# A change to a kernel

A Trainium2 kernel in raw Bass. Each change is traced through the code before it is run; then its result is given, and at the end why.

## The inputs

From the reference program:

~~~python
D_MODEL = 1024
BATCH = 1
SEQ = 512
DEPTH = 2
GRID_W = 64
Q_BLOCK = 128
ROPE_THETA = 10000.0
EPS = 1e-6
GQA_HEADS = 8
GQA_KV_HEADS = 2
GQA_GROUP = GQA_HEADS // GQA_KV_HEADS
GQA_HEAD_DIM = 64
GQA_WIDTH = GQA_HEADS * GQA_HEAD_DIM
GQA_KV_WIDTH = GQA_KV_HEADS * GQA_HEAD_DIM
MLA_HEADS = 8
MLA_Q_RANK = 256
MLA_KV_RANK = 128
MLA_NOPE_DIM = 64
MLA_ROPE_DIM = 32
MLA_V_DIM = 64
MLA_QK_DIM = MLA_NOPE_DIM + MLA_ROPE_DIM
MLA_WIDTH = MLA_HEADS * MLA_V_DIM
MIX_WIDTH = GQA_WIDTH + MLA_WIDTH
IN_SIZES = (GQA_WIDTH, GQA_KV_WIDTH, GQA_KV_WIDTH, MLA_Q_RANK, MLA_KV_RANK + MLA_ROPE_DIM)
IN_WIDTH = sum(IN_SIZES)
IN_OFFSETS = tuple(int(v) for v in np.cumsum(IN_SIZES)[:-1])
MEM_TOKENS = 256
MEM_HEADS = 4
MEM_HEAD_DIM = 128
MEM_WIDTH = MEM_HEADS * MEM_HEAD_DIM
N_EXPERTS = 16
EXPERT_FF = 512
EC_CAPACITY_FACTOR = 2
CHUNK = 64
D_MIX = D_MODEL
A_WIDTH = D_MIX // 4
A_HEADS = 4
A_HEAD_DIM = A_WIDTH // A_HEADS
A_BLOCK = 128
POOL_WINDOWS = (2, 4, 8, 16)
def setup_inputs(seed=0):
    out = dict(first_inputs(seed))
    for name, value in second_inputs(seed + 1).items():
        if name != "x":
            out[name + "_2"] = value
    return out
def setup_inputs(seed=0):
    import zlib
    import numpy as np
    out = dict(_drawn_inputs(seed))
    spreads = {}
    factors = {'ln_mem': 7.04, 'ln_mem_kv': 4.555, 'a_vnorm_g_2': 4.468, 'conv_b_2': 2.714}
    for name, (base, spread) in spreads.items():
        noise = np.random.default_rng([zlib.crc32(name.encode()), seed]).standard_normal(out[name].shape)
        drawn = base * np.exp(spread * noise) if base else spread * noise
        out[name] = __import__('jax').numpy.asarray(drawn.astype(out[name].dtype))
    for name, factor in factors.items():
        out[name] = (out[name] * factor).astype(out[name].dtype)
    return out
~~~

## The kernel

This version passes the check below. Parts that the changes do not touch are left out, as marked.

~~~python
from contextlib import ExitStack
import concourse.bass as bass
from concourse import mybir
F32 = mybir.dt.float32
F32R = mybir.dt.float32r
ALU = mybir.AluOpType
ACT = mybir.ActivationFunctionType
AX = mybir.AxisListType
EPS = 1e-6
KB = 1024
NT = 4
D = 1024
# ... lines 13 to 19 stand in the diff
V2 = dict(norm1=(0, 8), a_vnorm=(8, 2), b_scale=(10, 2), c_norm=(12, 4), norm2=(16, 8),
          conv_w=(24, 132), conv_b=(156, 44))
# ... lines 22 to 27 left out
OX, OH, OA, OST, OWH, OWL, OT, OC = (k * KB for k in (0, 16, 48, 136, 160, 172, 184, 196))
# ... lines 29 to 31 left out
    def mark(self, *keys):
        self.n += self.step
        for k in keys:
            self.val[k] = self.n
        return self.sem, self.step
    def point(self, *key):
        self.val[key] = self.n
    def at(self, *key):
        assert not self.strict or key in self.val, key
        return self.sem, self.val.get(key, 0)
    def free(self, b, n):
        return self.sem, self.val.get(("free", b, n), 0)
# ... lines 44 to 46 left out
    def wait_ge(self, sem, value):
        if self.seen.get(id(sem), 0) < value:
            self.eng.wait_ge(sem, value)
            self.seen[id(sem)] = value
class Dry:
    def same(self, *a, **k):
# ... lines 53 to 59 stand in the diff
class Order:
    def __init__(self):
# ... lines 62 to 70 left out
    def do(self, *step):
        self.steps.append(step)
    def take(self):
        b = min((b for b in self.banks if not b["held"]), key=lambda b: b["since"])
        b["held"] = True
        b["n"] += 1
        return b["i"], b["n"] - 1
    def drop(self, u):
        b = self.banks[u[0]]
        assert b["held"] and b["n"] - 1 == u[1]
        self.turn += 1
        b["held"], b["since"] = False, self.turn
# ... lines 83 to 89 left out
    def load(self, after=None):
# ... lines 91 to 95 left out
    def do_split(self):
        i = self.split
        if i >= min(NCH, self.limit) or (i >= NW and i - NW not in self.rel):
            return False
        while self.loaded <= i:
            self.load()
        self.split += 1
        self.do("whi", i)
        if self.held is None:
            self.do("wlo", i)
        else:
            self.held.append(i)
        self.load()
        return True
# ... lines 110 to 129 left out
    def tm(self, src, K, ntile, out, before={}):
# ... lines 131 to 148 left out
    def om(self, src, K, h, out, before={}):
# ... lines 150 to 174 left out
    def scale(self, ns, between=lambda: None):
# ... lines 176 to 440 left out
    def moe(self, l):
        self.do("point", "moe", l)
        n = 192
        self.eload, self.ecur = NS, 0
        def used(i):
# ... lines 446 to 452 stand in the diff
            self.do("eload", l, i, ("start",))
        i, u = self.fm(("moe", l), None)
        assert self.split == self.cur == self.limit
        self.do("point", "router", l)
        u2 = self.take()
        self.do("nstat", 3 * l + 2, u2)
# ... lines 459 to 465 stand in the diff
        u = self.take()
# ... lines 467 to 487 stand in the diff
        self.drop(u)
        self.drop(u2)
# ... lines 490 to 512 stand in the diff
                    self.do("expert1", l, j, kc, o, u, a)
                    used(a)
                    used(a + 1)
            self.do("act", l, j, G, U)
            self.drop(G)
            self.drop(U)
        def tact(j):
            u = self.take()
            self.do("tact", l, j, u)
            self.drop(u)
        def down(j):
            Y = [self.take(), self.take()]
            for hs in (((0,), (1,)) if j == 7 else ((0, 1),)):
                for k in range(4):
                    a = self.ecur + 2 * k
                    self.do("expert2", l, j, k, hs, Y, a)
                    if 1 in hs:
                        used(a)
                        used(a + 1)
                for h in hs:
                    self.do("yout", l, j, h, Y[h])
                    self.drop(Y[h])
            self.ecur += 8
        def scatter(j):
            for f in range(8):
                u = self.take()
                self.do("scatter", l, j, f, u)
                self.do("add", ("e", l, j), f, u, ("scatter", l, j, f))
# ... lines 541 to 570 stand in the diff
        self.do("point", "mixer2", l)
        ns = 6 + 2 * l
# ... lines 573 to 577 left out
        def parts():
# ... lines 579 to 750 left out
        for _ in range(NSTAGE - 1):
# ... lines 752 to 774 left out
def f(ap):
    return ap.bitcast(F32)
class Layout:
    def __init__(self, nc, ps, dram):
        self.ps, self.dram = ps, dram
        n = [0]
        def at(name, off, shape, dt=F32):
            n[0] += 1
            return nc.alloc_sbuf_tensor_at(f"{name}_{n[0]}", shape, dt, offset=B0 + off)
        def A(name, off, shape, dt=F32):
            return at(name, OA + off, shape, dt)
        def T(name, off, shape, dt=F32):
            return at(name, OT + off, shape, dt)
# ... lines 788 to 795 left out
        oc = OC + 1408 + 6 * KB
        self.vecs = at("vecs", oc, [128, NV])
        oc += NV * 4 + (-NV * 4) % 32
        self.st = at("st", oc, [128, 256])
        oc += 1024
        self.lng = at("lng", oc, [128, 8])
# ... lines 802 to 807 stand in the diff
        self.nacc = T("nacc", 10 * KB, [128, 512])
        Rx, Rm = A("Rx", 52 * KB, [128, 512]), T("Rm", 4 * KB, [128, 512])
# ... lines 810 to 814 left out
        self.ident = c0[:, C_ID:C_ID + 128]
        self.RT = c0[:, C_RT:C_RT + 128]
        self.b64 = c0[:, C_B64:C_B64 + 2]
        self.one = c0[:, C_ONE:C_ONE + 1]
        self.iota = c0[:, C_IOTA:C_IOTA + 64]
# ... lines 820 to 857 left out
        self.Pr, self.PT = {"mix": Pr, "mem": mPr}, {"mix": PT, "mem": mPT}
        self.SelT = [A(f"SelT{i}", (16 + 2 * i) * KB, [128, 512], F32R) for i in range(2)]
# ... lines 860 to 879 stand in the diff
        self.mask = T("mask", 5 * KB, [128, 4, 16])
# ... lines 881 to 888 stand in the diff
        self.ps2 = [A(f"ps2{i}", 10 * KB + 2112 * i, [128, 528]) for i in range(2)]
# ... lines 890 to 922 left out
    def pair(self, kind, l, p, h):
# ... lines 924 to 930 left out
        j = 2 * (p - 4) + h
# ... lines 932 to 938 stand in the diff
        k, e = divmod(r - 16, 2)
# ... lines 940 to 944 left out
NHEAD = dict(mix=2, mem=1)
# ... lines 946 to 958 left out
def vec1(M, l, n, k=0):
    c = l * NV1 + V1[n][0] + k
    return M.vecs[:, c:c + 1]
def vec2(M, l, n, k=0):
# ... lines 963 to 969 left out
def pe_program(eng, S, M, steps):
    q, pe = Queue(eng), eng
    def claim(u):
        b, n = u
        if n:
            q.wait_ge(*S.act.free(b, n - 1))
            q.wait_ge(*S.dve.free(b, n - 1))
        return M.ps[b]
    def operand(src, k):
        s, l = src
        q.wait_ge(*S.act.at("hi", src, k))
        if s == "y" and k < 4:
            q.wait_ge(*S.pool.at("lo", src, k))
        else:
            q.wait_ge(*S.dve.at("lo", src, k))
        return M.acts[src][k]
    q.wait_ge(*S.c0.at("c0"))
    for name, *a in steps:
# ... lines 988 to 1030 left out
        elif name == "nstat":
# ... lines 1032 to 1034 left out
            parts = [M.nacc]
# ... lines 1036 to 1168 left out
        elif name == "scores":
# ... lines 1170 to 1173 left out
            terms, v, scale = M.pair(kind, l, p, h)
# ... lines 1175 to 1268 left out
        elif name == "count":
# ... lines 1270 to 1276 left out
            for m in range(1, NT):
                t = pe.matmul(o[:, 16 * m:64], M.ones[:, :], mask[:, 0:64 - 16 * m], start=False, stop=m == NT - 1,
# ... lines 1279 to 1290 stand in the diff
            for i in range(4):
# ... lines 1292 to 1324 stand in the diff
                claim(u)
            w = []
# ... lines 1327 to 1333 stand in the diff
                    r = slice(64 * e, 64 * e + 64)
                    t = pe.matmul(M.ps[u[0]][r, :], M.xin[:, j % 2, k, r], w[e][:, kk * 512:(kk + 1) * 512],
                                  start=k == 0, stop=k == 7)
            t.then_inc(*S.pe.mark(("e", l, c), ("e", l, c + 1), ("gu", l, j, half)))
        elif name == "tact":
            l, j, u = a
            o = claim(u)
            q.wait_ge(*S.dve.at("hact", l, j))
            for i in range(4):
                t = pe.transpose(o[:, i * 128:(i + 1) * 128], M.hact[:, i * 128:(i + 1) * 128], M.ident)
            t.then_inc(*S.pe.mark(("tact", l, j)))
        elif name == "expert2":
            l, j, k, hs, Y, c = a
            w = []
            for e in range(2):
                q.wait_ge(*S.slot[(c + e) % NS].at("e", l, c + e))
                w.append(M.slots[l][(c + e) % NS])
            q.wait_ge(*S.act.at("eT", l, j))
            for h in hs:
                if k == 0:
                    claim(Y[h])
                for e in range(2):
                    r = slice(64 * e, 64 * e + 64)
                    t = pe.matmul(M.ps[Y[h][0]][r, :], M.eT[:, k, r], w[e][:, h * 512:(h + 1) * 512],
                                  start=k == 0, stop=k == 3)
            t.then_inc(*S.pe.mark(("e", l, c), ("e", l, c + 1), ("down", l, j), *(("down", l, j, h) for h in hs)))
# ... lines 1360 to 1366 stand in the diff
            pe.matmul(o, M.Yh[j % 2][:, c], M.SelT[j % 3][:, :], start=True, stop=False)
            t = pe.matmul(o, M.Yl[j % 2][:, c], M.SelT[j % 3][:, :], start=False, stop=True)
            t.then_inc(*S.pe.mark(("scatter", l, j, i)))
# ... lines 1370 to 1442 left out
def act_program(eng, S, M, steps):
    q, ac = Queue(eng), eng
    def copy(o, i, *keys, f=ACT.Copy, **kw):
        return ac.activation(o, i, f, **kw).then_inc(*S.act.mark(*keys))
    for name, *a in steps:
        if name == "point":
            S.act.point("point", *a)
        elif name == "start":
            ac.dma_start(M.c0[:, :], M.dram["c0"]).then_inc(*S.c0.mark(("c0",)))
            ac.dma_start(M.vecs[:, :], M.dram["vecs"]).then_inc(*S.vec.mark(("vec",)))
# ... lines 1453 to 1467 left out
        elif name == "whi":
            i, = a
            q.wait_ge(*S.stage[i % NSTAGE].at("load", i))
# ... lines 1471 to 1477 stand in the diff
            N = ntile * 128
            q.wait_ge(*S.pe.at("point", "attended", l))
# ... lines 1480 to 1491 left out
        elif name == "xt":
            m, half, u = a
            q.wait_ge(*S.pe.at("xt", m, half))
# ... lines 1495 to 1548 left out
        elif name == "scores":
            kind, l, n, u = a
            i, r = divmod(n, NHEAD[kind] * NT)
            scale = M.pair(kind, l, SEQ[kind][i], r // NT)[2]
# ... lines 1553 to 1640 left out
        elif name == "exp":
            l, = a
# ... lines 1643 to 1675 stand in the diff
            if j:
                q.wait_ge(*S.pe.at("down", l, j - 1))
            copy(M.eT[:, :, :], M.ps[u[0]][:, :].rearrange("p (a s) -> p a s", a=4), ("eT", l, j), ("free",) + u)
        elif name == "yout":
            l, j, h, u = a
            q.wait_ge(*S.pe.at("down", l, j, h))
            q.wait_ge(*S.dve.at("gate", l, j))
# ... lines 1683 to 1689 stand in the diff
            all_before(q, S, "mixer2", l)
            copy(M.v[:, j, :], M.ps[u[0]][:, :], ("gelu_v", l, j), ("free",) + u, f=ACT.Gelu_apprx_tanh)
# ... lines 1692 to 1753 left out
        elif name == "conv":
# ... lines 1755 to 1762 left out
            copy(M.t3[s + c][:, :], M.ps[u[0]][:, :], ("conv", l, j, c), f=ACT.Identity, bias=vec2(M, l, "conv_b", t),
                 scale=vec2(M, l, "conv_w", 88 + t))
# ... lines 1765 to 1774 left out
def pool_program(eng, S, M, steps):
    q, gp = Queue(eng), eng
    def after_own():
        if S.pool.n:
            q.wait_ge(S.pool.sem, S.pool.n)
# ... lines 1780 to 1791 left out
    for name, *a in steps:
# ... lines 1793 to 1823 left out
        elif name == "head_rot":
# ... lines 1825 to 1830 left out
            gp.tensor_tensor(r, r, M.cosg[:, :], ALU.mult).then_inc(*S.pool.mark(("head_cos", l, tile)))
        elif name == "mk":
            l, p, u, i = a
            for h in (2 * p, 2 * p + 1):
# ... lines 1835 to 1838 left out
                gp.tensor_copy(M.mk[64:128, h, :], M.krope[64:128, :]).then_inc(*S.pool.mark(("mk", l, h)))
        elif name == "y":
            l, g, j, u = a
            if g == 0:
                q.wait_ge(*S.act.at("hi", ("y", l), j))
                after_own()
                gp.tensor_tensor(M.ygl[:, j, :], M.tmp[j % 2][:, :], f(M.ygh[:, j, :]), ALU.subtract).then_inc(
                    *S.pool.mark(("lo", ("y", l), j)))
        elif name == "mem_rows":
            l, = a
            for m in range(2):
# ... lines 1850 to 1852 left out
                gp.tensor_scalar(c, c, EPS, None, ALU.add).then_inc(*S.pool.mark())
                power(c, 1, ("mem_scale", l, m))
        elif name == "softmax0":
            l, u = a
# ... lines 1857 to 1862 stand in the diff
            for t in M.xb + M.ps2:
                after_own()
                gp.memset(t[:, 0:16], 0.0).then_inc(*S.pool.mark(("edges", l)))
            for s in S.sgu:
                q.wait_ge(*s.at("sgu", l))
            after_own()
            gp.memset(M.sg[64:128, :, 0:64], 0.0).then_inc(*S.pool.mark(("sg_zero", l)))
# ... lines 1870 to 1877 left out
def sp_program(eng, S, M, steps):
    q, sp = Queue(eng), eng
    for name, *a in steps:
        if name == "start":
            for m in range(NT):
                sp.dma_start(M.xn[:, m, :], M.dram["x"][m * 128:(m + 1) * 128, :]).then_inc(*S.x_in[m].mark(("x_in",)))
        elif name == "load":
            i, after = a
            if i >= NSTAGE:
                q.wait_ge(*S.whi.at("w", i - NSTAGE))
                q.wait_ge(*S.wlo.at("w", i - NSTAGE))
# ... lines 1889 to 1891 left out
        elif name == "start2":
            for i, t in enumerate((M.cosg, M.sing, M.mcs)):
                sp.dma_start(t[:, :], M.dram["rope1"][i]).then_inc(*S.rope.mark(("rope", 0)))
# ... lines 1895 to 1897 left out
        elif name == "mem_load":
            l, = a
            all_before(q, S, "attended", l)
            for m in range(2):
                sp.dma_start(M.mx[:, m, :], M.dram["mem"][m * 128:(m + 1) * 128, :]).then_inc(
                    *S.mem_in[m].mark(("mem", l)))
        elif name == "early":
            l, = a
            all_before(q, S, "memory", l)
            for i in (0, 1, 2, 9, 10, 11, 12):
                sp.dma_start(M.slots[l][i][:, :], M.expert(l, i)).then_inc(*S.slot[i].mark(("e", l, i)))
        elif name == "eload":
# ... lines 1910 to 1917 left out
            elif after[0] == "router":
                q.wait_ge(*S.pe.at("point", "router", l))
            elif after[0] == "turned":
# ... lines 1921 to 1927 stand in the diff
            for i, t in enumerate((M.cosg, M.sing)):
                sp.dma_start(t[:, :], M.dram[("rope1", "rope2")[l]][i]).then_inc(*S.rope.mark(("rope", l + 1)))
        elif name == "m2_load":
# ... lines 1931 to 1933 left out
            sp.dma_start(M.sg[:, :, :], s[l, :, 0:512].rearrange("p (h t) -> p h t", h=4)).then_inc(
                *S.sgu[0].mark(("sgu", l)))
            sp.dma_start(M.bias[:, :, :], s[l, :, 512:768].rearrange("p (h t) -> p h t", h=2)).then_inc(
                *S.sgu[1].mark(("sgu", l)))
            sp.dma_start(M.bw[:, :, :], s[l, :, 768:1024].rearrange("p (h t) -> p h t", h=2)).then_inc(
                *S.sgu[2].mark(("sgu", l)))
            sp.dma_start(M.icnt[:, :, :], M.dram["pool"][:, 0:1024].rearrange("p (h t) -> p h t", h=2)).then_inc(
                *S.pool_in[0].mark(("pool", l)))
            sp.dma_start(M.B64[:, :], M.dram["pool"][:, 1024:1152]).then_inc(*S.pool_in[1].mark(("pool", l)))
            sp.dma_start(M.dt[:, :, :], M.dram["dtab"]).then_inc(*S.dtab.mark(("dtab", l)))
        elif name == "fg_load":
            q.wait_ge(*S.act.at("hi", ("inner", 1), 21))
            q.wait_ge(*S.dve.at("lo", ("inner", 1), 21))
            sp.dma_start(M.fg[:, :], M.dram["fing"][1]).then_inc(*S.fing.mark(("fing", 1)))
        elif name == "final":
            m, = a
            q.wait_ge(*S.dve.at("final", m))
            sp.dma_start(M.dram["out"][m * 128:(m + 1) * 128, :], M.xn[:, m, :]).then_inc(*S.out[m].mark(("out",)))
# ... lines 1952 to 1954 left out
def dve_program(eng, S, M, steps):
    q, ve = Queue(eng), eng
    def tt(o, a, b, op, *keys):
        ve.tensor_tensor(o, a, b, op).then_inc(*S.dve.mark(*keys))
    def stt(o, a, s, b, op0, op1, *keys):
        ve.scalar_tensor_tensor(out=o, in0=a, scalar=s, in1=b, op0=op0, op1=op1).then_inc(*S.dve.mark(*keys))
    def ts(o, a, s1, op0, *keys, s2=None, op1=None):
        if op1 is None:
            ve.tensor_scalar(o, a, s1, None, op0).then_inc(*S.dve.mark(*keys))
        else:
            ve.tensor_scalar(o, a, s1, s2, op0, op1).then_inc(*S.dve.mark(*keys))
    def after_own():
        q.wait_ge(S.dve.sem, S.dve.n)
# ... lines 1968 to 1986 left out
    for name, *a in steps:
# ... lines 1988 to 2023 left out
        elif name == "nrows":
# ... lines 2025 to 2029 left out
            for part, c in ((0, 8), (1, 0)) if ns == 6 else ((0, 0),):
                r = M.nacc if part else M.nrow
                ve.tensor_copy(r[:, :].rearrange("p (a f) -> p a f", a=NT),
                               M.st[:, c:c + NT].unsqueeze(2).to_broadcast([128, NT, 128])).then_inc(
                    *S.dve.mark(("nrows", ns, part)))
        elif name == "lng":
            q.wait_ge(*S.fing.at("fing", 0))
# ... lines 2037 to 2039 left out
            ve.memset(M.lng2[:, :, 0], 1.0).then_inc(*S.dve.mark(("lng",)))
        elif name == "wlo":
            i, = a
            q.wait_ge(*S.whi.at("w", i))
            q.wait_ge(*S.stage[i % NSTAGE].at("load", i))
# ... lines 2045 to 2051 stand in the diff
            (s, l), us, ntile, k0 = a
            N = ntile * 128
            for k, u in enumerate(us, k0):
# ... lines 2055 to 2088 left out
        elif name == "oscale":
# ... lines 2090 to 2092 left out
            ts(M.st[:, 16 + 4 * g:20 + 4 * g], M.ps[u[0]][:, 0:4], 1.0 / 512, ALU.mult, ("oscale", l, g), ("free",) + u,
               s2=EPS, op1=ALU.add)
# ... lines 2095 to 2167 left out
        elif name == "scores":
            kind, l, n, u = a
            c = 64 + 4 * (n % 8)
            scale = M.pair(kind, l, SEQ[kind][n // (NHEAD[kind] * NT)], 0)[2]
# ... lines 2172 to 2202 left out
        elif name == "y":
# ... lines 2204 to 2226 left out
            if g == 1:
                q.wait_ge(*S.act.at("hi", ("y", l), i))
                tt(M.y1l[:, j, :], M.tmp[j % 2][:, :], f(M.y1h[:, j, :]), ALU.subtract, ("lo", ("y", l), i))
        elif name == "mem_rows":
            l, = a
# ... lines 2232 to 2237 stand in the diff
            q.wait_ge(*S.pe.at("lg_turn", l))
            all_before(q, S, "moe", l)
            ve.tensor_reduce(M.st[:, 16:20], v, AX.X, ALU.max).then_inc(*S.dve.mark())
            after_own()
# ... lines 2242 to 2245 left out
            ve.tensor_tensor_scan(M.upto[:, :], M.one.to_broadcast([128, 128]), M.ident, 0.0, ALU.mult, ALU.add).then_inc(
                *S.dve.mark(("upto", l)))
        elif name == "softmax1":
            l, u = a
            q.wait_ge(*S.act.at("exp", l))
            ve.tensor_reduce(M.st[:, 20:24], M.lg[:, :, :], AX.X, ALU.add).then_inc(*S.dve.mark())
            after_own()
            ve.reciprocal(M.st[:, 24:28], M.st[:, 20:24]).then_inc(*S.dve.mark())
            after_own()
            tt(M.aff[:, :, :], M.lg[:, :, :], M.st[:, 24:28].unsqueeze(2).to_broadcast([128, 4, 16]), ALU.mult, ("aff", l))
        elif name == "topk":
# ... lines 2257 to 2260 left out
            for r in range(8):
                after_own()
                ve.max(M.m8[:, :], w).then_inc(*S.dve.mark())
                after_own()
                ve.match_replace(M.work[:, :], M.m8[:, :], w, -1.0).then_inc(
# ... lines 2266 to 2273 left out
            tt(M.posT[:, :, :], M.ps[u[0]][:, 0:64].rearrange("p (m e) -> p m e", m=4), M.mask[:, :, :], ALU.mult,
               ("posT", l), ("free",) + u)
# ... lines 2276 to 2288 stand in the diff
            aff = M.aff[:, :, :].rearrange("p m (j e) -> p (m j) e", e=2)
            rs = M.st[:, 0:4].unsqueeze(2).to_broadcast([128, 4, 8])
# ... lines 2291 to 2315 stand in the diff
            stt(M.th[:, :], M.th[:, :], 1.0, M.ps[G[0]][:, :], ALU.add, ALU.mult, ("free",) + G)
            after_own()
# ... lines 2318 to 2333 stand in the diff
            q.wait_ge(*S.pe.at("g_stat", l))
            ts(M.st[:, 16:20], M.ps[u[0]][:, 0:4], 1.0 / 256, ALU.mult, ("g_stat", l), ("free",) + u, s2=EPS, op1=ALU.add)
# ... lines 2336 to 2340 left out
        elif name == "g_mix":
            l, j, u = a
            q.wait_ge(*S.pe.at("g_mix", l, j))
            q.wait_ge(*S.sgu[1].at("sgu", l))
# ... lines 2345 to 2347 left out
        elif name == "means":
            l, j = a
            X, w, c = M.xb[j], M.ps2[0], M.ps2[1]
# ... lines 2351 to 2353 left out
            q.wait_ge(*S.pool_in[0].at("pool", l))
# ... lines 2355 to 2445 left out
        elif name == "inner":
            l, j = a
            s = 3 * (j % 2)
            cg, cv, th = M.t3[s][:, :], M.t3[s + 1][:, :], M.t3[s + 2][:, :]
# ... lines 2450 to 2459 left out
        elif name == "final":
            m, = a
            q.wait_ge(*S.pool.at("scale", 10, m))
            q.wait_ge(*S.fing.at("fing", 1))
            q.wait_ge(*S.pe.at("point", "closing", m))
            stt(M.xn[:, m, :], M.xt[:, m, :], M.st[:, 8 + m:9 + m], M.fg[:, :], ALU.mult, ALU.mult, ("final", m))
def build(nc, x_in, mem_in, wpk, wg, wu, wd, vecs_in, c0_in, rope1_in, rope2_in, dtab_in, pool_in, sgu_in,
          fing_in, out):
    with ExitStack() as ctx:
        sems = []
        def signal(name, step=1):
            s = Signal(ctx.enter_context(nc.semaphore(name)), step)
            sems.append(s)
            return s
# ... lines 2474 to 2480 stand in the diff
            program(Dry(), S, M, steps)
        for s in sems:
# ... lines 2483 to 2485 left out
        def _(e):
            pe_program(e, S, M, steps)
        @block.scalar
        def _(e):
            act_program(e, S, M, steps)
        @block.vector
        def _(e):
            dve_program(e, S, M, steps)
        @block.gpsimd
        def _(e):
            pool_program(e, S, M, steps)
        @block.sync
        def _(e):
            sp_program(e, S, M, steps)
class Semaphores:
    def __init__(self, signal):
        self.pe, self.act, self.dve, self.pool = (signal(f"{e}_done") for e in ("pe", "act", "dve", "pool"))
        self.whi, self.wlo = signal("w_high"), signal("w_low")
        self.c0, self.vec = signal("const_in", 16), signal("vecs_in", 16)
        self.x_in = [signal(f"x_in{m}", 16) for m in range(NT)]
# ... lines 2506 to 2511 stand in the diff
        self.pool_in = [signal(f"pool_in{m}", 16) for m in range(2)]
def _consts(np):
# ... lines 2514 to 2527 left out
    def axial(rot):
        ad = rot // 2
        inv = (np.float32(10000.0) ** (-np.arange(0, ad, 2, dtype=np.float32) / np.float32(ad))).astype(np.float32)
        row, col = (t // 64).astype(np.float32), (t % 64).astype(np.float32)
# ... lines 2532 to 2542 left out
    rope2 = np.stack([np.tile(np.cos(a), (4, 1)), np.tile(np.sin(a), (4, 1))]).astype(np.float32)
    lg = np.log1p(-np.exp2(-5.0 - np.arange(8)))
    p, c = np.arange(128)[:, None], np.arange(512)[None, :]
    dtab = np.zeros((128, 8, 512), np.float32)
# ... lines 2547 to 2556 left out
def kernel(**inputs):
# ... lines 2558 to 2561 left out
    I = {k: np.asarray(v) for k, v in inputs.items()}
# ... lines 2563 to 2615 left out
    sgu = np.zeros((2, 128, 1024), np.float32)
# ... lines 2617 to 2624 left out
    c0, rope1, rope2, dtab, pool = _consts(np)
    fing = np.stack([np.broadcast_to(I[n], (128, 1024)) for n in ("ln_final", "final_g_2")])
# ... lines 2627 to 2638 left out
~~~

## The check

Each version is built for the chip and then run in the instruction-level simulator with its race detector on. The run must end, and the outputs must be finite and agree with the reference within bounds. A version can fail by a data race, a semaphore race, a deadlock, NaN or inf, wrong values, a read of memory that it has not written, or a refusal by the build. The simulator fills memory that was never written with NaN and refuses most reads of bytes that still belong to an earlier tile. The race detector takes semaphore waits and drains, with what follows from them, as order. Queue order serves between TensorE's matmuls and transposes, except in the row-tile case below; on another engine it does not order a compute instruction's write after an earlier compute instruction's read, whatever the distance. It also counts as data races, when nothing orders them, two engines on one PSUM bank and 32-partition quadrant, reads included; two matmuls from different row tiles of one tiling mode into one bank and quadrant; and two Pool instructions in which different Q7 cores both read or both write the same 16 partitions, the cores being counted from each operand's start partition. A wait on an engine's compute instruction covers its earlier compute instructions. Most reads of SBUF or PSUM bytes last written under another tensor's name are refused, padding included.

## Change 1, to the kernel above

~~~diff
--- before.py
+++ after.py
@@ -13,7 +13,8 @@
 NSTAGE = 6
 NW = 3
 LAG = 5
-NS = 27
+NS = 32
+NX = 3
 V1 = dict(ln_mix=(0, 8), ln_mem=(8, 8), ln_mem_kv=(16, 8), ln_ffn=(24, 8), qn=(32, 1), kn=(33, 1),
           mla_q=(34, 2), mla_kv=(36, 1), on=(37, 8))
 NV1 = 45
@@ -53,7 +54,7 @@
         return self
     matmul = transpose = activation = tensor_tensor = tensor_scalar = scalar_tensor_tensor = same
     tensor_copy = tensor_reduce = reciprocal = max = match_replace = tensor_tensor_scan = same
-    memset = dma_start = wait_ge = then_inc = same
+    memset = dma_start = indirect_dma_start = wait_ge = then_inc = same
 SEQ = dict(mix=(4, 0, 1, 2, 3, 5, 6, 7), mem=(0, 1, 2, 3))
 POS = {kind: {p: i for i, p in enumerate(seq)} for kind, seq in SEQ.items()}
 SQ_PAST = {0: 4, 5: 1, 6: 2, 7: 3}
@@ -446,7 +447,7 @@
             if self.eload < n:
                 self.do("eload", l, self.eload, ("chunk", i))
                 self.eload += 1
-            elif i < n - NS + NSTAGE:
+            elif 3 <= i % NS < 3 + NSTAGE:
                 self.limit = NCH
                 self.load(("echunk", l, i))
         for i in range(13, 17):
@@ -459,7 +460,7 @@
         self.drop(u2)
         for j in range(NSTAGE):
             self.do("eload", l, 3 + j, ("split", self.limit - NSTAGE + j))
-        for j in range(17, 19):
+        for j in range(17, 23):
             self.do("eload", l, j, ("router",))
         self.do("logits", l, u, i)
         self.drop(u)
@@ -467,21 +468,23 @@
         self.do("lg_turn", l, u)
         self.do("softmax0", l, u)
         self.drop(u)
-        parts = [(p, m, half) for m in range(NT) for p in range(2) for half in range(2)]
+        parts = [(m, half) for m in range(NT) for half in range(2)]
         def xtok(k):
-            for p, m, half in parts[:k]:
+            for m, half in parts[:k]:
                 u = self.take()
-                self.do("xtok", l, p, m, half, u)
+                self.do("xtok", l, m, half, u)
                 self.drop(u)
+                if half:
+                    self.do("xstore", l, m)
             del parts[:k]
         xtok(1)
         self.do("exp", l)
-        xtok(2)
+        xtok(1)
         u = self.take()
         self.do("softmax1", l, u)
         xtok(len(parts))
         self.do("point", "turned", l)
-        for j in range(19, NS):
+        for j in range(23, NS):
             self.do("eload", l, j, ("turned",))
         u2 = self.take()
         self.do("topk", l, u, u2)
@@ -490,23 +493,28 @@
         u2 = self.take()
         self.do("count", l, u2)
         self.drop(u2)
-        def gather(g):
-            for kc in range(4):
-                u = self.take()
-                self.do("gather", l, g, kc, u)
-                self.drop(u)
+        def choose(g):
+            self.do("select", l, g)
+            if g == 0:
+                self.do("affr", l)
             for j in (2 * g, 2 * g + 1):
                 u = self.take()
                 self.do("gate", l, j, u)
                 self.drop(u)
-        def turn_sel(j):
-            for i in (j, j + 1):
+                if j < NX:
+                    self.do("fetch", l, j)
+        def turn_x(j):
+            for h in range(2):
                 u = self.take()
-                self.do("selT", l, i, u)
+                self.do("xT", l, j, h, u)
                 self.drop(u)
+            if j + NX < 8:
+                self.do("fetch", l, j + NX)
         def gate_up(j):
             G, U = self.take(), self.take()
             for kc in range(4):
+                if kc == 3 and 0 < j:
+                    tact(j - 1)
                 for o, u in enumerate((G, U)):
                     a = self.ecur
                     self.ecur += 2
@@ -541,30 +549,30 @@
                 self.drop(u)
                 if j == 7:
                     self.prep(3 * l + 3, f)
-        self.do("select", l, 0)
-        self.do("affr", l)
-        gather(0)
+        choose(0)
+        choose(1)
+        turn_x(0)
         for j in range(8):
-            if j in (1, 3, 5):
-                self.do("select", l, (j + 1) // 2)
             gate_up(j)
-            if j in (1, 3, 5):
-                gather((j + 1) // 2)
-                tact(j)
-                scatter(j - 1)
-            elif j == 0:
-                turn_sel(0)
-                tact(0)
-            else:
-                scatter(j - 1)
-                tact(j)
-                if j < 7:
-                    turn_sel(j)
-            down(j)
+            if j == 0:
+                choose(2)
+                choose(3)
+            if j < 7:
+                turn_x(j + 1)
+            self.do("selT", l, j)
+            if j:
+                if 1 < j < 7:
+                    scatter(j - 2)
+                down(j - 1)
+        tact(7)
+        scatter(5)
+        scatter(6)
         self.do("rope_load", l)
+        for _ in range(2):
+            self.do_split()
+        down(7)
+        self.do_split()
         self.do("point", "experts", l)
-        for _ in range(NW):
-            self.do_split()
         scatter(7)
     def mixer2(self, l):
         s = ("mix2", l)
@@ -802,6 +810,10 @@
         self.lng1 = at("lng1", oc + 32, [128, 8])
         self.lng2 = at("lng2", oc + 64, [128, 8, 2])
         oc += 128
+        self.identr = at("identr", oc, [128, 128], F32R)
+        self.token = at("token", oc + 512, [128, 4])
+        self.idx = at("idx", oc + 544, [128, 8], mybir.dt.uint32)
+        oc += 576
         assert B0 + oc <= 229344, oc
         self.nsq = [T("nsq0", 0, [128, 512]), T("nsq1", 2 * KB, [128, 512])]
         self.nrow = T("nrow", 8 * KB, [128, 512])
@@ -860,20 +872,22 @@
         self.SelT.append(T("SelT2", 8 * KB, [128, 512], F32R))
         self.Yh = [A(f"Yh{i}", (20 + 4 * i) * KB, [128, 1024], F32R) for i in range(2)]
         self.Yl = [T(f"Yl{i}", 4 * i * KB, [128, 1024], F32R) for i in range(2)]
-        self.xnh = at("xnh", OWH, [128, NT, D], F32R)
-        self.xnl = A("xnl", 0, [128, NT, D], F32R)
+        self.xtk = A("xtk", 0, [128, NT, D])
+        self.xr = [A(f"xr{i}", 4 * KB * i, [128, D]) for i in range(NX)]
         self.hact = A("hact", 28 * KB, [128, 512])
         self.eT = A("hT", 30 * KB, [128, 4, 128])
         self.xin = A("xin", 32 * KB, [128, 2, 8, 128])
-        self.Sel = A("Sel", 40 * KB, [128, 4, 256], F32R)
+        self.Sel = [A("Sel0", 40 * KB, [128, 4, 256], F32R), T("Sel1", 0, [128, 4, 256], F32R)]
+        self.row = A("row", 44 * KB, [128, 8, 64])
         self.th = A("th", 46 * KB, [128, 512])
         early = [A(f"ws{i}", (64 + 4 * i) * KB, [128, 1024]) for i in range(6)]
         wq = [A(f"wq{i}", (48 + 4 * i) * KB, [128, 1024]) for i in range(4)]
-        wr = [at(f"wr{i}", OWL + 4 * KB * (1 + i), [128, 1024]) for i in range(2)]
+        wr = [at(f"wr{i}", OWH + 4 * KB * i, [128, 1024]) for i in range(6)]
         wt = [at(f"wt{i}", OH + 4 * KB * i, [128, 1024]) for i in range(8)]
         ws = at("ws6", OC + 1408, [128, 1024])
+        wx = A("wx", 12 * KB, [128, 1024])
         self.slots = [early[0:3] + [self.stage[(38 * (l + 1) + i) % NSTAGE] for i in range(NSTAGE)] + early[3:] + [ws] +
-                      wq + wr + wt for l in range(2)]
+                      wq + wr + wt + [wx] for l in range(2)]
         self.work = T("work", 2 * KB, [16, 512])
         self.upto = T("upto", 4 * KB, [128, 128])
         self.ones = T("ones", 4 * KB + 512, [128, 128])
@@ -881,8 +895,8 @@
         self.aff = T("aff", 10 * KB, [128, 4, 16])
         self.posT = T("posT", 10 * KB + 256, [128, 4, 16])
         self.lg = T("lg", 10 * KB + 512, [128, 4, 16])
-        self.m8 = T("m8", 11 * KB, [16, 8])
-        self.affr = T("affr", 11 * KB + 32, [128, 4, 8, 6], F32R)
+        self.affr = T("affr", 10 * KB + 768, [128, 4, 8, 8], F32R)
+        self.m8 = T("m8", 11 * KB + 768, [16, 8])
         self.lgT = T("lgT", 6 * KB, [16, 512])
         self.Ar = [[A(f"Ar{i}_{j}", 5 * KB * i + 2 * (0, 1024, 1792, 2304)[j], [128, 512 - 128 * j]) for j in range(4)]
                    for i in range(2)]
@@ -932,7 +946,13 @@
         return [(self.mq[:, j, :], self.mk[:, j, :])], lambda kt: self.vm[:, kt, 64 * j:64 * j + 64], 96 ** -0.5
     def expert(self, l, i):
         wg, wu, wd = self.dram["wg"], self.dram["wu"], self.dram["wd"]
-        j, r = divmod(i, 24)
+        if i < 16:
+            j, r = 0, i
+        elif i < 184:
+            j, r = divmod(i - 16, 24)
+            j += r < 16
+        else:
+            j, r = 7, i - 168
         if r < 16:
             kc, s, e = r // 4, r // 2 % 2, r % 2
             return (wg, wu)[s][l, 2 * j + e, kc * 256:(kc + 1) * 256, :].rearrange("(p k) n -> p (k n)", p=128)
@@ -1279,12 +1299,14 @@
                               skip_group_check=True)
             t.then_inc(*S.pe.mark(("count", l)))
         elif name == "xtok":
-            l, p, m, half, u = a
+            l, m, half, u = a
             o = claim(u)
+            q.wait_ge(*S.dve.at("token"))
             for i in range(4):
-                x = operand(("moe", l), 4 * half + i)[p][:, m * 128:(m + 1) * 128]
-                t = pe.transpose(o[:, i * 128:(i + 1) * 128], f(x), M.ident)
-            t.then_inc(*S.pe.mark(("xtok", l, p, m, half)))
+                for p, x in enumerate(operand(("moe", l), 4 * half + i)):
+                    t = pe.matmul(o[:, i * 128:(i + 1) * 128], x[:, m * 128:(m + 1) * 128], M.identr[:, :], start=p == 0,
+                                  stop=p == 1)
+            t.then_inc(*S.pe.mark(("xtok", l, m, half)))
         elif name == "xt":
             m, half, u = a
             o = claim(u)
@@ -1292,33 +1314,23 @@
                 q.wait_ge(*S.dve.at("x", 9, 4 * half + i))
                 t = pe.transpose(o[:, i * 128:(i + 1) * 128], M.x[:, 4 * half + i, m * 128:(m + 1) * 128], M.ident)
             t.then_inc(*S.pe.mark(("xt", m, half)))
-        elif name == "gather":
-            l, g, kc, u = a
-            o = claim(u)
-            for kk in range(2):
-                c = slice(kc * 256 + kk * 128, kc * 256 + kk * 128 + 128)
-                for m in range(NT):
-                    q.wait_ge(*S.dve.at("select", l, g, m))
-                    for p, x in enumerate((M.xnh, M.xnl)):
-                        q.wait_ge(*S.act.at("xtok", l, p, m, kc // 2))
-                        t = pe.matmul(o[:, kk * 256:(kk + 1) * 256], x[:, m, c], M.Sel[:, m, :], start=m == 0 and p == 0,
-                                      stop=m == NT - 1 and p == 1)
-            t.then_inc(*S.pe.mark(("gather", l, g, kc)))
         elif name == "gate":
             l, j, u = a
             o = claim(u)
             q.wait_ge(*S.dve.at("affr", l))
             r = slice(j % 2 * 128, j % 2 * 128 + 128)
             for m in range(NT):
-                t = pe.matmul(o[:, 0:6], M.Sel[:, m, r], M.affr[:, m, j, :], start=m == 0, stop=m == NT - 1)
+                q.wait_ge(*S.dve.at("select", l, j // 2, m))
+                t = pe.matmul(o[:, 0:8], M.Sel[j // 2 % 2][:, m, r], M.affr[:, m, j, :], start=m == 0, stop=m == NT - 1)
             t.then_inc(*S.pe.mark(("gate", l, j)))
-        elif name == "selT":
-            l, j, u = a
+        elif name == "xT":
+            l, j, h, u = a
             o = claim(u)
-            r = slice(j % 2 * 128, j % 2 * 128 + 128)
-            for m in range(NT):
-                t = pe.transpose(o[:, m * 128:(m + 1) * 128], f(M.Sel[:, m, r]), M.ident)
-            t.then_inc(*S.pe.mark(("selT", l, j)))
+            q.wait_ge(*S.xr[j % NX].at("xr", l, j))
+            for i in range(4):
+                c = (4 * h + i) * 128
+                t = pe.transpose(o[:, i * 128:(i + 1) * 128], M.xr[j % NX][:, c:c + 128], M.ident)
+            t.then_inc(*S.pe.mark(("xT", l, j, h)))
         elif name == "expert1":
             l, j, kc, half, u, c = a
             if kc == 0:
@@ -1327,7 +1339,7 @@
             for e in range(2):
                 q.wait_ge(*S.slot[(c + e) % NS].at("e", l, c + e))
                 w.append(M.slots[l][(c + e) % NS])
-            q.wait_ge(*S.act.at("xin", l, j // 2, kc))
+            q.wait_ge(*S.act.at("xin", l, j, kc // 2))
             for kk in range(2):
                 k = 2 * kc + kk
                 for e in range(2):
@@ -1360,7 +1372,7 @@
         elif name == "scatter":
             l, j, i, u = a
             o = claim(u)[:, :]
-            q.wait_ge(*S.act.at("selT", l, j))
+            q.wait_ge(*S.dve.at("selT", l, j))
             q.wait_ge(*S.act.at("Yh", l, j, i // 4))
             q.wait_ge(*S.dve.at("Yl", l, j, i // 4))
             c = slice(i * 128, i * 128 + 128)
@@ -1471,7 +1483,7 @@
             if i >= NW:
                 q.wait_ge(*S.pe.at("w", i - NW))
             if i in (38, 76):
-                q.wait_ge(*S.pe.at("point", "experts", i // 38 - 1))
+                q.wait_ge(*S.pe.at("e", i // 38 - 1, 182))
             ac.activation(M.whi[i % NW][:, :], M.stage[i % NSTAGE][:, :], ACT.Copy).then_inc(*S.whi.mark(("w", i)))
         elif name == "feat":
             (s, l), us, ntile, k0 = a
@@ -1643,33 +1655,26 @@
             q.wait_ge(*S.dve.at("lg", l))
             copy(M.lg[:, :, :], M.lg[:, :, :], ("exp", l), f=ACT.Exp)
         elif name == "xtok":
-            l, p, m, half, u = a
-            q.wait_ge(*S.pe.at("xtok", l, p, m, half))
-            q.wait_ge(*S.pe.at("point", "router", l))
+            l, m, half, u = a
+            q.wait_ge(*S.pe.at("xtok", l, m, half))
             all_before(q, S, "moe", l)
-            o = (M.xnh, M.xnl)[p][:, m, half * 512:half * 512 + 512].rearrange("p (c k r) -> p c k r", c=2, k=2)
+            o = M.xtk[:, m, half * 512:half * 512 + 512].rearrange("p (c k r) -> p c k r", c=2, k=2)
             x = M.ps[u[0]][:, :].rearrange("p (c r k) -> p c k r", c=2, k=2)
-            copy(o, x, ("xtok", l, p, m, half), ("free",) + u)
-        elif name == "gather":
-            l, g, kc, u = a
-            q.wait_ge(*S.pe.at("gather", l, g, kc))
-            if g:
-                q.wait_ge(*S.pe.at("gu", l, 2 * g - 1, 1))
-            copy(M.xin[:, :, 2 * kc:2 * kc + 2, :].rearrange("p b k s -> p k b s"),
-                 M.ps[u[0]][:, :].rearrange("p (k b s) -> p k b s", k=2, b=2), ("xin", l, g, kc), ("free",) + u)
-        elif name == "selT":
-            l, j, u = a
-            q.wait_ge(*S.pe.at("selT", l, j))
-            if j > 2:
-                q.wait_ge(*S.pe.at("scatter", l, j - 3, 7))
-            copy(M.SelT[j % 3][:, :], M.ps[u[0]][:, :], ("selT", l, j), ("free",) + u)
+            copy(o, x, ("xtok", l, m, half), ("free",) + u)
+        elif name == "xT":
+            l, j, h, u = a
+            q.wait_ge(*S.pe.at("xT", l, j, h))
+            if j > 1:
+                q.wait_ge(*S.pe.at("gu", l, j - 2, 1))
+            copy(M.xin[:, j % 2, 4 * h:4 * h + 4, :], M.ps[u[0]][:, :].rearrange("p (k s) -> p k s", k=4),
+                 ("xin", l, j, h), ("free",) + u)
         elif name == "act":
             l, j, G, U = a
             q.wait_ge(*S.pe.at("gu", l, j, 0))
             if j:
                 q.wait_ge(*S.dve.at("hact", l, j - 1))
             q.wait_ge(*S.dve.at("gate", l, j))
-            copy(M.th[:, :], M.ps[G[0]][:, :], ("th", l, j), f=ACT.Tanh, scale=M.st[:, 36 + j % 4:37 + j % 4])
+            copy(M.th[:, :], M.ps[G[0]][:, :], ("th", l, j), f=ACT.Tanh, scale=M.st[:, 168 + j:169 + j])
         elif name == "tact":
             l, j, u = a
             q.wait_ge(*S.pe.at("tact", l, j))
@@ -1683,7 +1688,7 @@
             if j > 1:
                 q.wait_ge(*S.pe.at("scatter", l, j - 2, 7))
             copy(M.Yh[j % 2][:, h * 512:(h + 1) * 512], M.ps[u[0]][:, :], ("Yh", l, j, h),
-                 scale=M.st[:, 32 + j % 4:33 + j % 4])
+                 scale=M.st[:, 160 + j:161 + j])
         elif name == "gelu_v":
             l, j, u, i = a
             q.wait_ge(*S.dve.at("rs", i))
@@ -1857,6 +1862,16 @@
             all_before(q, S, "moe", l)
             after_own()
             gp.memset(M.ones[:, :], 1.0).then_inc(*S.pool.mark(("ones", l)))
+        elif name == "fetch":
+            l, j = a
+            q.wait_ge(*S.dve.at("idx", l, j))
+            for m in range(NT):
+                q.wait_ge(*S.xrow[m].at("xrow", l))
+            if j >= NX:
+                q.wait_ge(*S.pe.at("xT", l, j - NX, 1))
+            gp.indirect_dma_start(M.xr[j % NX][:, :], None, M.dram["xrow"][l][:, :],
+                                  bass.IndirectOffsetOnAxis(M.idx[:, j:j + 1], 0)).then_inc(
+                *S.xr[j % NX].mark(("xr", l, j)))
         elif name == "m2_zero":
             l, = a
             q.wait_ge(*S.pe.at("nturn", 6 + 2 * l, int(l == 0)))
@@ -1921,7 +1936,14 @@
                 q.wait_ge(*S.pe.at("point", "turned", l))
                 q.wait_ge(*S.act.at("point", "turned", l))
                 q.wait_ge(*S.dve.at("point", "turned", l))
+                if i == NS - 1:
+                    q.wait_ge(*S.xrow[NT - 1].at("xrow", l))
             sp.dma_start(M.slots[l][i % NS][:, :], M.expert(l, i)).then_inc(*S.slot[i % NS].mark(("e", l, i)))
+        elif name == "xstore":
+            l, m = a
+            for h in range(2):
+                q.wait_ge(*S.act.at("xtok", l, m, h))
+            sp.dma_start(M.dram["xrow"][l][m * 128:(m + 1) * 128, :], M.xtk[:, m, :]).then_inc(*S.xrow[m].mark(("xrow", l)))
         elif name == "rope_load":
             l, = a
             q.wait_ge(*S.pe.at("e", l, 174))
@@ -2045,7 +2067,7 @@
             if i >= NW:
                 q.wait_ge(*S.pe.at("w", i - NW))
             if i in (38, 76):
-                q.wait_ge(*S.pe.at("point", "experts", i // 38 - 1))
+                q.wait_ge(*S.pe.at("e", i // 38 - 1, 182))
             ve.tensor_tensor(M.wlo[i % NW][:, :], M.stage[i % NSTAGE][:, :], f(M.whi[i % NW][:, :]),
                              ALU.subtract).then_inc(*S.wlo.mark(("w", i)))
         elif name == "feat":
@@ -2232,6 +2254,14 @@
             for m in range(2):
                 q.wait_ge(*S.pool.at("mem_scale", l, m))
                 ts(M.mj[:, m, :], M.mx[:, m, :], M.st[:, 12 + m:13 + m], ALU.mult, ("mj", l, m))
+            if l == 0:
+                ve.tensor_tensor_scan(M.identr[:, :], M.one.to_broadcast([128, 128]), M.ident, 0.0, ALU.mult, ALU.add).then_inc(
+                    *S.dve.mark())
+                after_own()
+                ve.tensor_reduce(M.st[:, 255:256], f(M.identr[:, :]), AX.X, ALU.add).then_inc(*S.dve.mark())
+                after_own()
+                stt(M.token[:, :], M.iota[:, 0:4], 128.0, M.st[:, 255:256].to_broadcast([128, 4]), ALU.mult, ALU.subtract)
+                ve.tensor_copy(M.identr[:, :], M.ident).then_inc(*S.dve.mark(("token",)))
         elif name == "softmax0":
             l, u = a
             v = M.ps[u[0]][:, 0:64].rearrange("p (m e) -> p m e", m=4)
@@ -2276,13 +2306,12 @@
         elif name == "select":
             l, g = a
             q.wait_ge(*S.dve.at("posT", l))
-            if g:
-                q.wait_ge(*S.pe.at("selT", l, 2 * g - 1))
-                q.wait_ge(*S.pe.at("gate", l, 2 * g - 1))
+            if g > 1:
+                q.wait_ge(*S.pe.at("gate", l, 2 * g - 3))
             for m in range(NT):
                 pb = M.posT[:, m, 4 * g:4 * g + 4].unsqueeze(2).to_broadcast([128, 4, 64])
-                tt(M.Sel[:, m, :].rearrange("p (e s) -> p e s", e=4), pb, M.iota.unsqueeze(1).to_broadcast([128, 4, 64]),
-                   ALU.is_equal, ("select", l, g, m))
+                tt(M.Sel[g % 2][:, m, :].rearrange("p (e s) -> p e s", e=4), pb,
+                   M.iota.unsqueeze(1).to_broadcast([128, 4, 64]), ALU.is_equal, ("select", l, g, m))
         elif name == "affr":
             l, = a
             ap = M.affr[:, :, :, 0:4].rearrange("p m j (e n) -> p (m j) e n", n=2)
@@ -2291,25 +2320,39 @@
             q.wait_ge(*S.dve.at("aff", l))
             ve.tensor_copy(ap[:, :, :, 0], aff).then_inc(*S.dve.mark())
             ts(M.affr[:, :, :, 4], rs, 0.5, ALU.mult)
+            ve.tensor_copy(M.affr[:, :, :, 6:8], M.token[:, :].unsqueeze(2).unsqueeze(3).to_broadcast([128, 4, 8, 2])).then_inc(
+                *S.dve.mark())
             after_own()
             tt(ap[:, :, :, 1], aff, f(ap[:, :, :, 0]), ALU.subtract)
             stt(M.affr[:, :, :, 5], rs, 0.5, f(M.affr[:, :, :, 4]), ALU.mult, ALU.subtract, ("affr", l))
         elif name == "gate":
             l, j, u = a
-            c = j % 4
+            o = M.ps[u[0]]
             q.wait_ge(*S.pe.at("gate", l, j))
-            if j > 3:
-                q.wait_ge(*S.act.at("th", l, j - 4))
-                q.wait_ge(*S.act.at("Yh", l, j - 4, 1))
-                q.wait_ge(*S.dve.at("Yl", l, j - 4, 1))
+            ve.tensor_copy(M.idx[:, j:j + 1], o[:, 6:7]).then_inc(*S.dve.mark(("idx", l, j)))
+            ve.tensor_copy(M.st[:, 184 + j:185 + j], o[:, 6:7]).then_inc(*S.dve.mark())
             for e in range(2):
                 r = slice(64 * e, 64 * e + 64)
-                ve.tensor_reduce(M.st[r, 32 + c:33 + c], M.ps[u[0]][r, 2 * e:2 * e + 2], AX.X, ALU.add).then_inc(
-                    *S.dve.mark())
-            h = M.st[:, 36 + c:37 + c]
-            ve.tensor_reduce(h, M.ps[u[0]][:, 4:6], AX.X, ALU.add).then_inc(*S.dve.mark(("free",) + u))
+                ve.tensor_reduce(M.st[r, 160 + j:161 + j], o[r, 2 * e:2 * e + 2], AX.X, ALU.add).then_inc(*S.dve.mark())
+            h = M.st[:, 168 + j:169 + j]
+            ve.tensor_reduce(h, o[:, 4:6], AX.X, ALU.add).then_inc(*S.dve.mark(("free",) + u))
             after_own()
-            ts(M.st[:, 40 + c:41 + c], h, h, ALU.mult, ("gate", l, j), s2=2.0, op1=ALU.mult)
+            ts(M.st[:, 176 + j:177 + j], h, h, ALU.mult, ("gate", l, j), s2=2.0, op1=ALU.mult)
+        elif name == "selT":
+            l, j = a
+            if j == 0:
+                q.wait_ge(*S.pe.at("gate", l, 7))
+                ts(M.row[:, 0, 0:8], M.iota[:, 0:8], 64.0, ALU.mult, s2=-65.0, op1=ALU.add)
+                after_own()
+                ve.tensor_copy(M.st[:, 192:200], M.row[:, 0, 0:8]).then_inc(*S.dve.mark())
+                after_own()
+                tt(M.row[:, :, :], M.iota.unsqueeze(1).to_broadcast([128, 8, 64]),
+                   M.st[:, 192:200].unsqueeze(2).to_broadcast([128, 8, 64]), ALU.add)
+                after_own()
+            if j > 2:
+                q.wait_ge(*S.pe.at("scatter", l, j - 3, 7))
+            ts(M.SelT[j % 3][:, :], M.row[:, :, :].rearrange("p a b -> p (a b)"), M.st[:, 184 + j:185 + j], ALU.is_equal,
+               ("selT", l, j))
         elif name == "act":
             l, j, G, U = a
             q.wait_ge(*S.act.at("th", l, j))
@@ -2318,16 +2361,17 @@
             q.wait_ge(*S.pe.at("gu", l, j, 1))
             if j:
                 q.wait_ge(*S.pe.at("down", l, j - 1))
-            stt(M.hact[:, :], M.th[:, :], M.st[:, 40 + j % 4:41 + j % 4], M.ps[U[0]][:, :], ALU.mult, ALU.mult,
+            stt(M.hact[:, :], M.th[:, :], M.st[:, 176 + j:177 + j], M.ps[U[0]][:, :], ALU.mult, ALU.mult,
                 ("hact", l, j), ("free",) + U)
         elif name == "yout":
             l, j, h, u = a
             if j > 1:
                 q.wait_ge(*S.pe.at("scatter", l, j - 2, 7))
-            q.wait_ge(*S.dve.at("gate", l, j))
+            if j == 0:
+                q.wait_ge(*S.pe.at("gate", l, 7))
             o = slice(h * 512, (h + 1) * 512)
             q.wait_ge(*S.act.at("Yh", l, j, h))
-            stt(M.Yl[j % 2][:, o], M.ps[u[0]][:, :], M.st[:, 32 + j % 4:33 + j % 4], f(M.Yh[j % 2][:, o]), ALU.mult,
+            stt(M.Yl[j % 2][:, o], M.ps[u[0]][:, :], M.st[:, 160 + j:161 + j], f(M.Yh[j % 2][:, o]), ALU.mult,
                 ALU.subtract, ("Yl", l, j, h), ("free",) + u)
         elif name == "g_stat":
             l, u = a
@@ -2474,7 +2518,8 @@
         S = Semaphores(signal)
         ps = [ctx.enter_context(nc.psum_tensor(f"ps{i}", [128, 512], F32)) for i in range(8)]
         M = Layout(nc, ps, dict(x=x_in, mem=mem_in, wpk=wpk, wg=wg, wu=wu, wd=wd, vecs=vecs_in, c0=c0_in, rope1=rope1_in,
-                                rope2=rope2_in, dtab=dtab_in, pool=pool_in, sgu=sgu_in, fing=fing_in, out=out))
+                                rope2=rope2_in, dtab=dtab_in, pool=pool_in, sgu=sgu_in, fing=fing_in, out=out,
+                                xrow=[nc.dram_tensor(f"xrow{l}", (512, D), F32, kind="Internal").ap() for l in range(2)]))
         steps = Order().whole()
         programs = (pe_program, act_program, dve_program, pool_program, sp_program)
         for program in programs:
@@ -2506,6 +2551,8 @@
         self.out = [signal(f"out{m}", 16) for m in range(NT)]
         self.stage = [signal(f"stage_in{i}", 16) for i in range(NSTAGE)]
         self.slot = [signal(f"expert_in{i}", 16) for i in range(NS)]
+        self.xrow = [signal(f"rows_out{m}", 16) for m in range(NT)]
+        self.xr = [signal(f"rows_in{i}", 16) for i in range(NX)]
         self.rope, self.fing, self.dtab = signal("rope_in", 16), signal("fing_in", 16), signal("dtab_in", 16)
         self.mem_in = [signal(f"mem_in{m}", 16) for m in range(2)]
         self.sgu = [signal(f"sgu_in{m}", 16) for m in range(3)]
~~~

### Trace

1. The diff in order:
 - NS 27→32, NX=3, `indirect_dma_start` added to Dry.
 - `used` reloads the stages when `3 <= i % NS < 9`; router eloads 17–22, turned eloads 23–31.
 - xtok loses its p loop and gains `xstore`; `choose`, `fetch`, `turn_x` replace the gathers; `tact(j-1)` moves into `gate_up(j)`.
 - The expert loop runs `scatter(j-2)` then `down(j-1)`; two splits precede `down(7)`.
 - New SBUF: identr, token, idx, xtk, xr, Sel1, row, wx; wr becomes 6 slots from OWH; affr and m8 move.
 - `expert` order is remapped; PE xtok becomes matmuls; xT is new; selT moves to DVE.
 - Split waits move to chunk 182; gate columns move to st 160–191; DRAM `xrow` and 7 semaphores are new.

2. Slots. 3+6+3+1+4+6+8+1 = 32. wr holds indices 17–22, over OWH to OT (160–184 KB). Their last chunks are 177–182, so the split wait on `("e", ..., 182)` covers whi and wlo. Stage slots 3–8 end with chunks 163–168, six reloads, which equals NSTAGE. This closes.

3. Chunk order. `gate_up(0)` uses 0–15, `gate_up(1)` 16–31, `down(0)` 32–39. `expert(32)`: divmod(16, 24) gives (0, 16), so j=0, wd. `expert(16)` gives j=1. `expert(176)`: divmod(160, 24) = (6, 16), `down(6)`. 184–191 give j=7, r=16–23. The order matches the use.

4. Token arithmetic. The scan makes a row of ones from column p on, with sum 128-p. With iota starting at 1 (the row formula's -65 agrees), token = 128m + p. row = 64a - 1 + iota, 0 to 511. `after_own` separates the reduce from the later identr rewrite, and "token" is marked on that rewrite. The values fit.

5. Overlaid memory. xtk fills A 0–16 KB and xr takes 0–12 KB; can a fetch land before a row store has read xtk? `fetch` waits on all four xrow semaphores. wx at 12 KB overlays only `xtk[:, 3, :]`, and eload 31 waits `S.xrow[NT - 1]`. Sel1 (T 0–4 KB) overlays Yl0, whose first write waits `S.pe.at("gate", l, 7)`. affr spans T 10 KB+768 to 11 KB+768, where m8 begins. The A map continues row 44–46, th 46–48, wq 48–64 without overlap.

6. Sel reuse. select(2) waits gate(1) and select(3) waits gate(3), which are the last readers of Sel[0] and Sel[1]. Closed.

7. Space. The high end grows by 576 bytes, and the exact total needs B0 and NV, which are left out. The printed lines give no reason to call it over the limit.

8. The reordered loop against bank release. DVE `act` frees G in the stt on th, before it waits. It then runs `q.wait_ge(*S.pe.at("gu", l, j, 1))` and, `if j:`, `q.wait_ge(*S.pe.at("down", l, j - 1))`. Only after that does the hact stt mark `("free",) + U`. So U of trip j is freed only after `down(j-1)`. Does PE need that bank before `down(j-1)`?

9. Trip j=0: `gate_up(0)`, choose(2), choose(3), turn_x(1). `if j` is false, so U is freed without a down wait. Trip j=1: `gate_up(1)` with `tact(0)` inside, then turn_x(2) takes two banks, no scatter, and down(0) takes two. `take` picks the smallest `since`, and G and U were dropped last, so these four come from the other six banks. PE reaches down(0), hact(1) follows, and this trip completes.

10. Trip j=2: `gate_up(2)` drops G, then U, after "act". If all eight banks are available, the oldest-first order is six others, G, U.
 - turn_x(3) takes two of the six. The `selT` step takes none.
 - `1 < 2 < 7`, so scatter(0) comes next, one bank per f, each dropped at once.
 - f=0 to 3 take the remaining four, f=4 takes G (freed already), f=5 takes U.
 Each dropped bank has a later `since` than U, so none is reused first. A bank held elsewhere would only make U come up sooner.

11. PE scatter f=5 does `o = claim(u)`, which waits `S.dve.free(b, n - 1)`, the mark of hact(2). DVE stands at act(2), waiting for PE's `("down", l, 1)`. On PE, down(1) follows scatter(0) in the step list, and PE runs its list in order. PE waits for DVE and DVE waits for PE.

12. Can something else release it? `S.pe.at("down", l, 1)` is overwritten by every k of expert2, so it holds the count after k=3, which only the real down(1) reaches. The scatter's `add` steps sit behind act(2) on DVE and cannot help. ACT can finish act(2) and xT(3), but it does not perform DVE's increment. In the old order `down(j-1)` stood before all of trip j, so the same wait was already met; the new order puts a scatter's eight takes in front of it.

13. Remaining places. turn_x(j+1) before down(j-1) needs only xr, filled by Pool from idx values all computed in trip 0, and xin frees by gu(j-1), already issued. Slot reloads behind the stall wait for consumed chunks and do not break the cycle. No earlier race stands out: SelT, Yh and Yl reuse each wait on the matching scatter.

14. The forecast rests on the cycle in steps 10 and 11. It follows from fixed instruction order and the oldest-first bank choice, so it is met on every schedule in layer 0 at trip j=2. A space refusal stays merely possible. The run is expected to stop with PE and DVE waiting on each other.

Verdict before the run: it deadlocks (chance of passing: 5 in 100).

### Result

The version deadlocked.

~~~text
DeadlockException: Deadlock detected!
simulate(): machine quiescent with 32 timeline(s) still parked — deadlock:
  core 0 I-12701: parked on SemWait { wait: SyncWait { sync_type: semaphore, id: 100, ant_name: Some("pe_done"), wait_mode: sem_ge_imm, wait_value: Some(341), wait_reg: None }, receive_overhead_ns: 8 }
  core 0 I-16058: parked on SemWait { wait: SyncWait { sync_type: semaphore, id: 100, ant_name: Some("pe_done"), wait_mode: sem_ge_imm, wait_value: Some(341), wait_reg: None }, receive_overhead_ns: 7 }
[cut]
~~~

## Trying a fix

Steps 10 and 11. The two printed `pe_done` waits for 341 are likely DVE's `down(1)` wait in `act(2)` and ACT's in `yout(1)`, one mark. `hact` only has to outlast `tact(j-1)`, now inside `gate_up(j)`: the `gu` wait covers it, so the `down` wait goes.

~~~diff
--- before.py
+++ after.py
@@ -2360,6 +2360,4 @@
             after_own()
             q.wait_ge(*S.pe.at("gu", l, j, 1))
-            if j:
-                q.wait_ge(*S.pe.at("down", l, j - 1))
             stt(M.hact[:, :], M.th[:, :], M.st[:, 176 + j:177 + j], M.ps[U[0]][:, :], ALU.mult, ALU.mult,
                 ("hact", l, j), ("free",) + U)
~~~

The last `gu` mark of trip j comes after `tact(j-1)` in PE order, so `hact` is still overwritten only after its reader. U is then freed without `down(j-1)`, and `scatter(j-2)` can claim it. No memory or mark count changes. ACT's similar wait before writing `eT` stays, because its `down` precedes that transpose. The remaining risk is a fault beyond trip 2 that the stall hid, or one in left-out lines. Chance of passing: 82 in 100.

The patched version passed the check.

The run confirms that the program ends and passes with the `down` wait gone; the patched version was not run on a chip. The patch cures the fault: `hact` keeps its guard through the last `gu` mark, and U is freed early enough for `scatter(j-2)`. It gives up no overlap and no part of the change. Which engine owns each printed wait for 341 is still a likely reading.

## Why change 1 failed

The rule that decides the case comes from the code: PE runs its steps in order, and `claim` waits until a bank's previous use is freed. The earlier kernel had the same wait before freeing U, but there `down(j-1)` was issued before `gate_up(j)`. On a chip these semaphore waits could not be satisfied either, and the Trainium skill's page on debugging hangs lists unsatisfiable waits as a hang cause.

The trace in hindsight. The forecast was right. Steps 8 to 11 decided it, with the correct cause. The counts of slots, chunks and banks recompute as written.

Step 13 is false in "idx values all computed in trip 0": choose(0) and choose(1) run before the loop and give idx 0 to 3, and only idx 4 to 7 come in trip 0. This does not affect the cycle. Step 1 is also false in "7 semaphores are new": `rows_out` and `rows_in` add seven, and the `expert_in` list, sized by NS, grows by five more, so twelve are new. This does not affect the cycle either.

Step 12 places the `add` steps on DVE, which rests on left-out lines. Step 7 left the space total open; since the program was built and simulated, the result settles that it fits. The pass of the patched version also clears the new buffers and DRAM rows for the check.

To carry over. When a loop is reordered so that PE takes more banks before a step, look for another engine that frees one of those banks only after waiting on that step, and walk the oldest-first bank order from the first trip with the extra takes on.
